# A change to a kernel

A Trainium2 kernel in Tile for eight cores. Each change is traced through the code before it is run; then its result is given, and at the end why.

## The inputs

From the reference program:

~~~python
D_MODEL = 1024
BATCH = 1
SEQ = 256
DEPTH = 2
MIX_W = D_MODEL
GROUP_W = MIX_W // 2
N_EVEN = (DEPTH + 1) // 2
N_ODD = DEPTH // 2
RMS_EPS = 1e-6
D_FF = 2816
HG_HEADS = 4
HG_DK = GROUP_W // HG_HEADS
HG_DV = GROUP_W // HG_HEADS
HG_CHUNK = 32
SC_CH = GROUP_W
CONV_W = 3
ML_HEADS = 4
ML_DH = GROUP_W // ML_HEADS
ML_CHUNK = 64
MB_HEADS = 4
MB_DH = GROUP_W // MB_HEADS
MB_BLOCK = 256
MB_TOPK = 3
MB_QCHUNK = 64
ROPE_THETA = 500000.0
ROPE_DIM = MB_DH // 4
AB_IN = 4 * GROUP_W + 3 * SC_CH
CD_IN = 4 * GROUP_W + 2 * ML_HEADS + 3 * GROUP_W
kernel_name = "hybrid_hgrn2_shortconv_mlstm_moba_macaron"
_drawn_inputs = setup_float32
def setup_float32(seed: int = 0) -> dict:
    key = jax.random.key(0)
    ks = jax.random.split(key, 17)
    def dense(k, shape, fan_in):
        return jax.random.normal(k, shape, jnp.float32) * fan_in ** -0.5
    def gain(k, shape):
        return 1.0 + 0.02 * jax.random.normal(k, shape, jnp.float32)
    gate_bias = jnp.stack([0.1 * jax.random.normal(ks[13], (N_ODD, ML_HEADS), jnp.float32),
                           jnp.linspace(3.0, 6.0, ML_HEADS, dtype=jnp.float32)[None, :]
                           + 0.1 * jax.random.normal(ks[14], (N_ODD, ML_HEADS), jnp.float32)], axis=1)
    return {
        "x": jax.random.normal(ks[0], (BATCH, SEQ, D_MODEL), jnp.float32),
        "ffn_norm": gain(ks[1], (DEPTH, 2, D_MODEL)),
        "ffn_w_in": dense(ks[2], (DEPTH, 2, D_MODEL, 2 * D_FF), D_MODEL),
        "ffn_w_out": dense(ks[3], (DEPTH, 2, D_FF, D_MODEL), D_FF),
        "mix_norm": gain(ks[4], (DEPTH, D_MODEL)),
        "ab_w_in": dense(ks[5], (N_EVEN, D_MODEL, AB_IN), D_MODEL),
        "ab_w_out": dense(ks[6], (N_EVEN, MIX_W, D_MODEL), MIX_W),
        "hgrn_lb_logits": 0.1 * jax.random.normal(ks[7], (DEPTH + 1, HG_HEADS * HG_DK), jnp.float32),
        "hgrn_out_norm": gain(ks[8], (N_EVEN, HG_HEADS, HG_DV)),
        "conv_w": dense(ks[9], (N_EVEN, CONV_W, SC_CH), CONV_W),
        "conv_b": 0.02 * jax.random.normal(ks[10], (N_EVEN, SC_CH), jnp.float32),
        "cd_w_in": dense(ks[11], (N_ODD, D_MODEL, CD_IN), D_MODEL),
        "cd_w_out": dense(ks[12], (N_ODD, MIX_W, D_MODEL), MIX_W),
        "mlstm_gate_bias": gate_bias,
        "mlstm_out_norm": gain(ks[15], (N_ODD, ML_HEADS, ML_DH)),
        "final_norm": gain(ks[16], (D_MODEL,)),
    }
def setup_float32(seed=0):
    import zlib
    import numpy as np
    out = dict(_drawn_inputs(seed))
    spreads = {}
    factors = {'ffn_norm': 3.174,
     'hgrn_lb_logits': 8.0,
     'hgrn_out_norm': 7.911,
     'conv_b': 4.3,
     'mlstm_out_norm': 8.0,
     'final_norm': 2.861}
    for name, (base, spread) in spreads.items():
        noise = np.random.default_rng([zlib.crc32(name.encode()), seed]).standard_normal(out[name].shape)
        drawn = base * np.exp(spread * noise) if base else spread * noise
        out[name] = jnp.asarray(drawn.astype(out[name].dtype))
    for name, factor in factors.items():
        out[name] = (out[name] * factor).astype(out[name].dtype)
    return out
def setup_inputs():
    return {k: jnp.asarray(v).astype(jnp.bfloat16) for k, v in setup_float32(0).items()}
~~~

## The kernel

This version passes the check below. Parts that the changes do not touch are left out, as marked.

~~~python
import math
import numpy as np
import concourse.bass as bass
from concourse import mybir
BF = mybir.dt.bfloat16
F32 = mybir.dt.float32
I32 = mybir.dt.int32
U8 = mybir.dt.uint8
ALU = mybir.AluOpType
ACT = mybir.ActivationFunctionType
AX = mybir.AxisListType
D = 1024
FF = 2816
FS = FF // 8
EPS = 1e-6
# ... lines 16 to 19 left out
def _np_bf16(a):
    import ml_dtypes
    return np.ascontiguousarray(a).astype(ml_dtypes.bfloat16)
def _bc(ap, n, axis):
    u = ap.unsqueeze(axis)
    shape = list(u.shape)
    shape[axis] = n
    return u.to_broadcast(shape) if hasattr(u, "to_broadcast") else u.broadcast_to(shape)
class K:
    pass
def kernel(tc, ins, outs):
# ... lines 31 to 50 stand in the diff
        tc.sbuf_pool(name="work", bufs=2) as sp,
        tc.psum_pool(name="ps", bufs=8) as psp,
    ):
        def psum(dtype=F32, cols=512):
            return psp.tile([128, cols], dtype, name="ps", tag="ps")
        jj, ii = np.meshgrid(np.arange(128), np.arange(128), indexing="ij")
        ident_np = np.eye(128, dtype=np.float32)
        sel_np = (np.arange(128)[:, None] % 16 == np.arange(16)[None, :]).astype(np.float32)
        perm = np.zeros((128, 128), np.float32)
# ... lines 60 to 67 stand in the diff
        sin = np.sin(ang).T.astype(np.float32)
        cs_np = np.concatenate([np.concatenate([cos, cos], 0), np.concatenate([sin, sin], 0)], axis=1)
        maskbig = np.where(jj <= ii, 0.0, 1e9).astype(np.float32)
        cf_np = np.concatenate([ident_np, maskbig], axis=1)
        causal_np = (jj <= ii).astype(np.uint8)
        cb_d = nc.inline_tensor(_np_bf16(cb_np), name="cbf")
# ... lines 74 to 94 stand in the diff
            wo = wp.tile([128, 3, D], BF, name=f"wo{l}{s}")
            src = ffn_w_in[l, s, :, :].rearrange("(c p) n -> p c n", p=128)
            ops = []
            for c0 in range(0, 8, step):
                for g in range(2):
                    ops.append((0.273 * step, lambda c0=c0, g=g: nc.sync.dma_start(
                        out=win[:, c0:c0 + step, g, :], in_=src[:, c0:c0 + step, bass.ds(pid * FS + g * FF, FS)])))
            for m in range(3):
                M = 128 if m < 2 else 96
                ops.append((0.75, lambda m=m, M=M: nc.sync.dma_start(out=wo[0:M, m, :], in_=ffn_w_out[l, s, m * 128:m * 128 + M, :])))
            return (win, wo), ops
        def col_loads(dst, w, spec):
            src = w[0, :, :].rearrange("(c p) n -> p c n", p=128)
            return [(n / 128 * 1.456, lambda d0=d0, s0=s0, n=n: nc.sync.dma_start(out=dst[:, :, d0:d0 + n], in_=src[:, :, bass.ds(s0, n)]))
                    for d0, s0, n in spec]
        def out_loads(dst, w):
            return [(0.38, lambda i=i: nc.sync.dma_start(out=dst[i * 64:(i + 1) * 64, :], in_=w[0, bass.ds(pid * 64 + i * 512, 64), :]))
                    for i in range(2)]
        W = {}
        queue = []
# ... lines 115 to 146 stand in the diff
        queue.append((0.1, lambda: nc.sync.dma_start(
            out=gb[:, 64:128], in_=ins["mlstm_out_norm"][0, bass.ds(hd, 1), bass.ds(par * 64, 64)].to_broadcast([128, 64]))))
        for g in range(2):
# ... lines 150 to 155 stand in the diff
            (640, pid * 64 + 3080, 64), (704, pid * 64 + 1536, 64),
# ... lines 157 to 166 stand in the diff
            credit[0] += us
            if credit[0] < queue[0][0] * 0.5:
                return
            gate = nc.gpsimd.memset(gate_t[0:1, 0:1], 0.0)
            while queue and credit[0] >= queue[0][0] * 0.5:
                d, f = queue.pop(0)
                credit[0] -= d
                tc.add_manual_dep(f().ins, gate.ins.name, mybir.DependencyInfo(mybir.DependencyClass.Sync, mybir.DependencyReason.DATA),
                                  reason="pace the weight loads")
        zer = pp.tile([128, 128], F32, name="zer")
        nc.vector.memset(zer[:], 0.0)
        epsc = pp.tile([128, 1], F32, name="epsc")
        nc.vector.memset(epsc[:], EPS)
        mhalf = pp.tile([128, 1], F32, name="mhalf")
        nc.vector.memset(mhalf[:], -0.5)
        attn_sb = [pp.tile([128, 128], BF, name=f"attn{h}") for h in range(2)]
        ktil = [pp.tile([128, 5, 128], BF, name=f"ktil{h}") for h in range(2)]
        vml = [pp.tile([128, 129], BF, name=f"vml{h}") for h in range(2)]
        zbuf = pp.tile([128, 258], F32, name="zbuf")
# ... lines 186 to 189 left out
        nc.gpsimd.memset(zbuf[:, 0:2], 0.0)
        NB = 6
        ND = 2
        rsb = [[pp.tile([128, D], BF, name=f"rs{b}{h}") for h in range(2)] for b in range(ND)]
        hTb = [[pp.tile([128, 8, 8, 16], BF, name=f"hT{b}{h}") for h in range(2)] for b in range(ND)]
        Rb = [[pp.tile([128, 8, 16], F32, name=f"R{b}{h}") for h in range(2)] for b in range(ND)]
        shared = [t[:] for grp in (rsb, hTb, Rb) for row in grp for t in row]
        rsb, hTb, Rb = rsb * 3, hTb * 3, Rb * 3
        with tc.collective(replica_groups=GROUPS, shared_outs=shared, sems=36) as cc:
            sem_it = iter(cc.sems)
            def bcast(dst, src, **kw):
                s = next(sem_it)
# ... lines 202 to 243 stand in the diff
                    nc.tensor.transpose(pt[:, c * 32:(c + 1) * 32], xown[:, c * 128:(c + 1) * 128], ident[0:32, 0:32])
                for h in range(2):
                    xr = pp.tile([128, 8, 16], F32, name=f"x0{h}")
                    nc.vector.tensor_copy(xr[:], pt[:, 0:256].rearrange("p (c t) -> p c t", c=8)[:, :, h * 16:(h + 1) * 16])
                    xres[h] = xr
            def send_partial(b, h, po):
                part = sp.tile([128, D], BF, name="part")
                nc.scalar.copy(part[:, 0:512], po[0][:])
                nc.vector.tensor_copy(part[:, 512:1024], po[1][:])
                bcast(rsb[b][h][:], part[:], rearrange="R (S t) c -> S (R t) c")
            def ffn_block(b, h, w, scale, gain):
# ... lines 255 to 258 left out
                def mm(m, ps, cs_, gs=(0, 1), o=0):
                    M = sizes[m]
                    for g in gs:
                        for c in cs_:
                            nc.tensor.matmul(ps[0:M, o + g * 128:o + (g + 1) * 128], win[:, c, g, m * 128:m * 128 + M], hT[h][c],
                                             start=(c == 0), stop=(c == 7))
                def act(m, ps, pu=None):
                    M = sizes[m]
                    sgs[m] = sp.tile([128, 128], BF, name="sg")
                    if R[h] is None:
                        nc.scalar.activation(sgs[m][0:M, :], ps[0:M, 0:128], ACT.Silu)
                        gus[m] = (pu or ps)[0:M, 128:256]
                    else:
                        gu = sp.tile([128, 2, 128], F32, name="gu")
                        nc.vector.tensor_tensor(gu[0:M], ps[0:M, 0:256].rearrange("p (g t) -> p g t", g=2), _bc(R[h][0:M, :], 2, 1), ALU.mult)
                        nc.scalar.activation(sgs[m][0:M, :], gu[0:M, 0, :], ACT.Silu)
                        gus[m] = gu[0:M, 1, :]
                def hmul(m):
                    M = sizes[m]
                    nc.vector.tensor_tensor(hid[0:M, m, :], sgs[m][0:M, :], gus[m], ALU.mult)
                if b == 0 and h == 0:
                    pss = [(psum(), psum()) for _ in range(3)]
                    for c0 in range(0, 8, 2):
# ... lines 282 to 287 stand in the diff
                            hmul(m - 1)
                    yield "i"
                else:
                    for m in range(3):
                        ps = psum()
                        mm(m, ps, range(8))
                        act(m, ps)
                        if m:
                            hmul(m - 1)
                        yield f"i{m}"
                hmul(2)
                po = [psum(), psum()]
# ... lines 300 to 304 left out
                yield "o"
                yield from norm_block(b, h, scale, gain)
            def norm_block(b, h, scale, gain):
                ps = psum()
                for c in range(8):
                    nc.tensor.matmul(ps[:, c * 16:(c + 1) * 16], rsb[b][h][:, c * 128:(c + 1) * 128], sel, start=True, stop=True)
                xn = pp.tile([128, 8, 16], F32, name=f"x{b + 1}{h}")
                nc.vector.scalar_tensor_tensor(xn[:].rearrange("p c t -> p (c t)"), ps[:, 0:128], scale,
                                               xres[h][:].rearrange("p c t -> p (c t)"), ALU.mult, ALU.add)
                xg = sp.tile([128, 8, 16], BF, name="xg")
                nc.vector.tensor_tensor(xg[:], xn[:], _bc(gain, 16, 2), ALU.mult)
                bcast(hTb[b][h][:], xg[:], repeat="R p c t -> S p R c t")
                sq = sp.tile([128, 8, 16], BF, name="sq")
                nc.scalar.activation(sq[:], xn[:], ACT.Square)
                xres[h] = xn
# ... lines 320 to 346 stand in the diff
                rc = sp.tile([128, 1], F32, name="rcol")
                nc.vector.tensor_tensor_reduce(out=junk[:], in0=R[h], in1=identf, scale=1.0, scalar=0.0,
                                               op0=ALU.mult, op1=ALU.add, accum_out=rc[:])
                return rc
# ... lines 351 to 359 stand in the diff
            def mix_out(b, h, y, yT, rows, wo):
                pt = psum(BF, 1024)
                nc.tensor.transpose(pt[:, 0:128], y[:], ident)
                nc.vector.tensor_copy(yT[0:rows, :], pt[0:rows, 0:128])
                po = [psum(), psum()]
                for n in range(2):
                    nc.tensor.matmul(po[n][:], yT[:], wo[:, n * 512:(n + 1) * 512], start=True, stop=True)
                send_partial(b, h, po)
            S_sb = pp.tile([128, 128], BF, name="S_sb")
            def mixer_ab(b, h, scale, gain):
# ... lines 370 to 391 stand in the diff
                    nc.vector.tensor_tensor_scan(P[:, s], f[:, s], zer[:, s], 1.0, ALU.mult, ALU.add)
                Ri = sp.tile([128, 128], F32, name="Ri")
                nc.vector.reciprocal(Ri[:], P[:])
                qd = sp.tile([128, 128], BF, name="qd")
                nc.vector.tensor_tensor(qd[:], q[:], P[:], ALU.mult)
                kt = ktil[h]
                flat = kt[:].rearrange("p a b -> p (a b)")
                diag = flat[:, 0:640].rearrange("p (i r) -> p i r", r=160)[:, :, 0:32]
                nc.vector.tensor_tensor(diag, k[:].rearrange("p (i r) -> p i r", r=32), Ri[:].rearrange("p (i r) -> p i r", r=32), ALU.mult)
                v = sp.tile([128, 128], BF, name="vhg")
                nc.scalar.activation(v[:], pig[:, 0:128], ACT.Copy, scale=rc[:])
                gs = sp.tile([128, 64], F32, name="gs")
                nc.scalar.activation(gs[:], pig[:, 128:192], ACT.Silu, scale=rc[:])
                yield "c1"
                pa = psum()
                nc.tensor.matmul(pa[:, 0:32], kt[:, 0, :], qd[:, 0:32], start=True, stop=True)
                for I in range(1, 5 if h == 0 else 4):
                    nc.vector.tensor_scalar(kt[:, I, 0:I * 32], kt[:, I - 1, 0:I * 32], P[:, I * 32 - 1:I * 32], None, ALU.mult)
                    if I < 4:
                        nc.tensor.matmul(pa[:, I * 32:(I + 1) * 32], kt[:, I, :], qd[:, I * 32:(I + 1) * 32], start=True, stop=True)
                po = psum()
                if h == 1:
                    Pf = sp.tile([128, 128], F32, name="Pf")
                    nc.vector.tensor_tensor_scan(Pf[:], f[:], zer[:], 1.0, ALU.mult, ALU.add)
                    qS = sp.tile([128, 128], BF, name="qS")
                    nc.vector.tensor_tensor(qS[:], q[:], Pf[:], ALU.mult)
                    nc.tensor.matmul(po[:, 0:128], qS[:], S_sb[:], start=True, stop=False)
                nc.vector.copy_predicated(attn_sb[h][:], cau[:], pa[:, 0:128])
                nc.tensor.matmul(po[:, 0:128], attn_sb[h][:], v[:], start=(h == 0), stop=True)
                yield "c2"
                ucb = sp.tile([128, 2, 128], F32, name="ucb")
                nc.vector.tensor_tensor(ucb[:], pcv[:, 0:256].rearrange("p (g t) -> p g t", g=2), _bc(R[h], 2, 1), ALU.mult)
                z = zbuf[64:128, 2 + h * 128:2 + h * 128 + 128]
# ... lines 425 to 435 stand in the diff
                nc.vector.tensor_tensor(gsg[:], gs[:], gbf[:, 0:64], ALU.mult)
                yield "cv"
                jk = sp.tile([128, 128], F32, name="jk")
                ss = sp.tile([128, 4], F32, name="ssm")
                nc.scalar.activation(jk[:], po[:, 0:128], ACT.Square, scale=1.0 / math.sqrt(128.0), accum_out=ss[:, 0:1])
                nc.gpsimd.tensor_scalar(ss[:, 1:2], ss[:, 0:1], EPS, None, ALU.add)
                nc.gpsimd.tensor_tensor(ss[:, 2:3], ss[:, 1:2], mhalf[:], ALU.pow)
                y = sp.tile([128, 128], BF, name="y")
                nc.gpsimd.memset(y[:, 64:128], 0.0)
                nc.vector.scalar_tensor_tensor(y[:, 0:64], po[:, 0:64], ss[:, 2:3], gsg[:], ALU.mult, ALU.mult)
                yield "n"
                mix_out(b, h, y, yT, 64, wabo)
                yield "o"
                if h == 0:
                    ptk = psum(BF, 1024)
                    nc.tensor.transpose(ptk[:, 0:128], kt[:, 4, :], ident)
                    kE = sp.tile([128, 128], BF, name="kE")
                    nc.scalar.copy(kE[:], ptk[:, 0:128])
                    pS = psum()
                    nc.tensor.matmul(pS[:, 0:128], kE[:], v[:], start=True, stop=True)
                    nc.scalar.copy(S_sb[:], pS[:, 0:128])
                    yield "st"
                yield from norm_block(b, h, scale, gain)
            kqm = [pp.tile([128, 2, 128], BF, name=f"kqm{h}") for h in range(2)]
            kqb = [pp.tile([128, 2, 128], BF, name=f"kqb{h}") for h in range(2)]
            vmb = [pp.tile([128, 64], BF, name=f"vmb{h}") for h in range(2)]
            gat = [pp.tile([128, 7, 128], F32, name=f"gat{h}") for h in range(2)]
            acol = [pp.tile([128, 4], F32, name=f"acol{h}") for h in range(2)]
# ... lines 464 to 469 stand in the diff
                    nc.gpsimd.tensor_copy(wgr[:, :, g, :], wg8[:, :, bass.ds(ghd + g * 4, 1)].to_broadcast([128, 8, 128]))
            def mixer_cd(b, h, scale, gain):
                pg, pm, pb, pv = psum(), psum(), psum(), psum()
                for g in (1, 0):
                    for c in range(8):
# ... lines 475 to 480 stand in the diff
                ax = sp.tile([128, 128], F32, name="ax")
                nc.scalar.activation(ax[:], G[:, 1, :], ACT.Abs, bias=bf_)
                ex = sp.tile([128, 128], F32, name="ex")
                nc.scalar.activation(ex[:], ax[:], ACT.Exp, scale=-1.0)
                lx = sp.tile([128, 128], F32, name="lx")
# ... lines 486 to 501 stand in the diff
                nc.vector.tensor_tensor(t2[:], pr[0:32, 0:256].rearrange("p (g t) -> p g t", g=2), _bc(sinT[:, h * 128:(h + 1) * 128], 2, 1), ALU.mult)
                nc.vector.tensor_tensor(kb[0:32], t1[:], t2[:], ALU.add)
                yield "p3"
                nc.vector.tensor_tensor(G[:, 2, :], mn[:], lx[:], ALU.subtract)
                prevB = 0.0 if h == 0 else gat[0][:, 3, 127:128]
                prevM = 0.0 if h == 0 else gat[0][:, 5, 127:128]
                nc.vector.tensor_tensor_scan(G[:, 3, :], G[:, 2, :], zer[:], prevB, ALU.add, ALU.add)
                nc.vector.scalar_tensor_tensor(G[:, 4, :], G[:, 0, :], bi, G[:, 3, :], ALU.add, ALU.subtract)
                nc.vector.tensor_tensor_scan(G[:, 5, :], G[:, 4, :], G[:, 4, :], prevM, ALU.max, ALU.max)
                nc.vector.tensor_tensor(G[:, 6, :], G[:, 3, :], G[:, 5, :], ALU.add)
                jk = sp.tile([128, 128], F32, name="junkd")
                nc.vector.tensor_tensor_reduce(out=jk[:], in0=G[:, 4, :], in1=identf, scale=1.0, scalar=0.0,
                                               op0=ALU.mult, op1=ALU.add, accum_out=acol[h][:, 0:1])
                jk2 = sp.tile([128, 128], F32, name="junkd")
                nc.vector.tensor_tensor_reduce(out=jk2[:], in0=G[:, 6, :], in1=identf, scale=1.0, scalar=0.0,
                                               op0=ALU.mult, op1=ALU.add, accum_out=acol[h][:, 1:2])
                em = sp.tile([128, 1], F32, name="em")
                nc.scalar.activation(em[:], acol[h][:, 1:2], ACT.Exp, scale=-1.0)
                yield "g"
                psS = psum()
# ... lines 522 to 525 left out
                nc.tensor.matmul(psS[:, o0:o0 + 128], ident, mneg, start=False, stop=True)
                nk = (h + 1) * 128
                mx = sp.tile([128, 4], F32, name="mx")
                nc.vector.reduce_max(mx[:, 0:1], psS[:, 0:nk], axis=AX.X, negate=True)
                nc.vector.tensor_scalar(mx[:, 1:2], mx[:, 0:1], SC, None, ALU.mult)
                Pm = sp.tile([128, 256], BF, name="Pm")
                nc.scalar.activation(Pm[:, 0:nk], psS[:, 0:nk], ACT.Exp, scale=SC, bias=mx[:, 1:2], accum_out=mx[:, 2:3])
                km = kqm[h]
                nc.vector.scalar_tensor_tensor(km[:, 0, :], pm[:, 0:128], SC, R[h], ALU.mult, ALU.mult)
                nc.vector.tensor_tensor(km[:, 1, :], pm[:, 128:256], R[h], ALU.mult)
                nc.scalar.activation(vml[h][:, 0:128], pv[:, 0:128], ACT.Copy, scale=rc[:])
                nc.scalar.activation(vmb[h][:], pv[:, 128:192], ACT.Copy, scale=rc[:])
                oc = sp.tile([128, 64], F32, name="oc")
                nc.vector.tensor_scalar(oc[:], pv[:, 192:256], rc[:], -80.0, ALU.mult, ALU.max)
                so = sp.tile([128, 3, 64], F32, name="so")
                nc.scalar.activation(so[:, 0, :], oc[:], ACT.Exp, scale=-1.0)
                nc.scalar.activation(so[:, 1, :], so[:, 0, :], ACT.Ln, bias=1.0)
                nc.scalar.activation(so[:, 2, :], so[:, 1, :], ACT.Exp, scale=-1.0)
                sgo = sp.tile([128, 64], F32, name="sgo")
                nc.gpsimd.tensor_tensor(sgo[:], so[:, 2, :], gbf[:, 64:128], ALU.mult)
                yield "m1"
                psm = psum()
                for j in range(h + 1):
                    nc.tensor.matmul(psm[:, j * 128:(j + 1) * 128], kqm[j][:, 1, :], km[:, 0, :], start=True, stop=True)
                ptp = psum(BF, 1024)
                for j in range(h + 1):
                    nc.tensor.transpose(ptp[:, j * 128:(j + 1) * 128], Pm[:, j * 128:(j + 1) * 128], ident)
                dds = []
                for j in range(h + 1):
# ... lines 555 to 559 left out
                    dds.append(dd)
                Es = []
                for j in range(h + 1):
                    E = sp.tile([128, 128], F32, name="E")
                    nc.scalar.activation(E[:], dds[j][:], ACT.Exp, scale=-1.0)
                    Es.append(E)
# ... lines 566 to 568 left out
                pn = psum()
# ... lines 570 to 573 left out
                pob = psum()
# ... lines 575 to 578 left out
                yield "m2"
                dn = sp.tile([128, 8], F32, name="dn")
                jk3 = sp.tile([128, 128], F32, name="jk")
                nc.scalar.activation(jk3[:], pn[:, 0:128], ACT.Square, scale=1.0 / math.sqrt(128.0), accum_out=dn[:, 4:5])
# ... lines 583 to 586 left out
                nc.vector.scalar_tensor_tensor(dn[:, 5:6], dn[:, 3:4], EPS, dn[:, 4:5], ALU.mult, ALU.add)
                nc.gpsimd.tensor_tensor(dn[:, 6:7], dn[:, 5:6], mhalf[:], ALU.pow)
                nc.vector.scalar_tensor_tensor(y[:, 0:64], pn[:, 0:64], dn[:, 6:7], sgo[:], ALU.mult, ALU.mult)
                yield "x"
                yT = sp.tile([128, 128], BF, name="yT")
                mix_out(b, h, y, yT, 128, wcdo)
                yield "o"
                yield from norm_block(b, h, scale, gain)
            def final(h):
                rc = rcol(h)
                pt = psum(BF, 1024)
                hc = sp.tile([128, 8, 8, 16], BF, name="hc")
                nc.vector.tensor_copy(hc[:], hTb[5][h][:].rearrange("p r c t -> p c r t"))
                for c in range(8):
                    nc.tensor.transpose(pt[:, c * 128:(c + 1) * 128], hc[:, c, :, :].rearrange("p r t -> p (r t)"), ident)
                ot = sp.tile([128, D], BF, name="ot", tag="big")
                nc.scalar.activation(ot[:, 0:512], pt[:, 0:512], ACT.Copy, scale=rc[:])
# ... lines 604 to 628 stand in the diff
                    assert got == what, (tok, got)
            for c in chains.values():
                assert next(c, None) is None
            assert not queue
~~~

## The check

Each version is built for the chip and then run in the instruction-level simulator with its race detector on. The run must end, and the outputs must be finite and agree with the reference within bounds. A version can fail by a data race, a semaphore race, a deadlock, NaN or inf, wrong values, a read of memory that it has not written, or a refusal by the build. The simulator fills memory that was never written with NaN and refuses most reads of bytes that still belong to an earlier tile. Tile gives a tile its slot at its first write; tiles of one tag take their slots in the order in which the code first writes them, while other ready work may be reordered; a deadlock over slots is found when the kernel is built. The race detector takes semaphore waits and drains, with what follows from them, as order. Queue order serves between TensorE's matmuls and transposes, except in the row-tile case below; on another engine it does not order a compute instruction's write after an earlier compute instruction's read, whatever the distance. It also counts as data races, when nothing orders them, two engines on one PSUM bank and 32-partition quadrant, reads included; two matmuls from different row tiles of one tiling mode into one bank and quadrant; and two Pool instructions in which different Q7 cores both read or both write the same 16 partitions, the cores being counted from each operand's start partition. A wait on an engine's compute instruction covers its earlier compute instructions. Most reads of SBUF or PSUM bytes last written under another tensor's name are refused, padding included.

## Change 1, to the kernel above

~~~diff
--- before.py
+++ after.py
@@ -31,20 +31,17 @@
     with tc.manual_schedule():
         _kernel(tc, ins, outs)
 SCRIPT = """
-A.n0 A.i L.3 B.n0 B.i0 A.o L.1.5 B.i1 B.i2 A.s L.1.5 B.o L.1.5 A.r L.0.7
-A.p1 A.p2 B.s L.1.5 B.r L.0.7 A.c1 B.p1 B.p2 A.c2 A.cv A.n A.o L.2.2 A.st B.c1 B.c2 A.s L.1.5 A.r L.0.7 B.cv B.n B.o L.2.2
-A.i0 A.i1 B.s L.1.5 A.i2 B.r L.0.7 A.o L.2.2 B.i0 B.i1 A.s L.1.5 B.i2 A.r L.0.7 B.o L.2.2
-A.i0 A.i1 B.s L.1.5 A.i2 B.r L.0.7 A.o L.2.2 B.i0 B.i1 A.s L.1.5 B.i2 A.r L.0.7 B.o L.2.2
-A.p1 A.p2 A.p3 B.s L.1.5 B.r L.0.7 A.g A.m1 B.p1 B.p2 B.p3 A.m2 A.x A.o L.2.2 B.g B.m1 A.s L.1.5 A.r L.0.7 B.m2 B.x B.o L.2.2
-A.i0 A.i1 B.s A.i2 B.r A.o L.20 B.i0 B.i1 A.s B.i2 A.r B.o
+X.warm A.n0 A.ia B.n0 A.i L.1.5 B.i0 A.o L.1.5 X.own X.late B.i1 B.i2 A.s L.1.5 B.o L.1.5 A.r L.1.5
+A.pa A.pb B.s L.1.5 A.pd A.c1 B.r L.0.7 B.pa A.c2 B.pb A.cv A.n B.pd B.c1 A.o L.1.5 A.st B.c2 B.cv A.s L.1.5 B.n A.r L.1.5 A.i0 B.o L.1.5
+A.i1 B.s L.1.5 A.i2 B.r L.0.7 A.o L.1.5 B.i0 B.i1 A.s L.1.5 B.i2 A.r L.0.7 B.o L.1.5
+A.i0 A.i1 B.s L.1.5 A.i2 B.r L.0.7 A.o L.1.5 B.i0 X.cd B.i1 A.s L.1.5 B.i2 A.r L.0.7 B.o L.1.5 X.lnexp
+A.pa A.pb B.s L.1.5 A.pd B.r L.0.7 A.p3 A.g A.m1 B.pa A.m2 B.pb A.x B.pd A.o L.1.5 B.p3 B.g B.m1 A.s L.1.5 B.m2 A.r L.1.5 B.x X.silu A.i0 B.o L.1.5
+A.i1 B.s A.i2 B.r A.o L.20 B.i0 B.i1 A.s B.i2 A.r B.o
 A.f B.s B.r B.f
 """
 def _kernel(tc, ins, outs):
     nc = tc.nc
     out = outs[0]
-    pid = nc.partition_id()
-    hd = pid // 2
-    par = pid % 2
     with (
         tc.sbuf_pool(name="wts", bufs=1) as wp,
         tc.sbuf_pool(name="per", bufs=1) as pp,
@@ -60,8 +57,11 @@
         for p in range(16):
             perm[p + 16, p] = -1.0
             perm[p, p + 16] = 1.0
+        eps_np = np.zeros((128, 16), np.float32)
+        eps_np[0] = _np_bf16(np.float32(EPS * D)).astype(np.float32)
+        eps_np[1] = np.float32(EPS * D) - eps_np[0]
         maskneg = np.where(ii <= jj, 0.0, -1e30).astype(np.float32)
-        cb_np = np.concatenate([ident_np, sel_np, perm, maskneg, np.full((128, 128), 1.0 / D, np.float32)], axis=1)
+        cb_np = np.concatenate([ident_np, sel_np, perm, maskneg, np.full((128, 128), 1.0 / D, np.float32), eps_np], axis=1)
         inv = np.float32(500000.0) ** (-np.arange(16, dtype=np.float32) * np.float32(2.0) / np.float32(32))
         ang = np.arange(256, dtype=np.float32)[:, None] * inv[None, :]
         cos = np.cos(ang).T.astype(np.float32)
@@ -74,21 +74,32 @@
         cs_d = nc.inline_tensor(cs_np, name="csn")
         cf_d = nc.inline_tensor(cf_np, name="cff")
         cu_d = nc.inline_tensor(causal_np, name="cau")
-        cb = pp.tile([128, 528], BF, name="cb")
+        cb = pp.tile([128, 544], BF, name="cb")
         ident, sel = cb[:, 0:128], cb[:, 128:144]
         permT, mneg, ones_d = cb[:, 144:272], cb[:, 272:400], cb[:, 400:528]
+        epsr = cb[:, 528:544]
         cs = pp.tile([32, 512], F32, name="cs")
         cosT, sinT = cs[:, 0:256], cs[:, 256:512]
         cf = pp.tile([128, 256], F32, name="cf")
         identf, mbig = cf[:, 0:128], cf[:, 128:256]
         cau = pp.tile([128, 128], U8, name="cau")
         x = ins["x"]
-        stg = pp.tile([128, 128], BF, name="stg")
-        nc.vector.memset(stg[:], 0.0)
         xin = [pp.tile([128, D], BF, name=f"xin{h}") for h in range(2)]
         nc.sync.dma_start(out=xin[0][:], in_=x[0, 0:128, :])
         nc.scalar.dma_start(out=cb[:], in_=cb_d[:, :])
-        nc.sync.dma_start(out=stg[0:32, :], in_=ins["ffn_norm"][:, :, :].rearrange("l s (c p) -> (l s c) p", p=128))
+        stg = pp.tile([56, 128], BF, name="stg")
+        stl = pp.tile([7, 128], BF, name="stl")
+        nc.scalar.dma_start(out=stg[0:32, :], in_=ins["ffn_norm"][:, :, :].rearrange("l s (c p) -> (l s c) p", p=128))
+        nc.scalar.dma_start(out=stg[32:48, :], in_=ins["mix_norm"][:, :].rearrange("l (c p) -> (l c) p", p=128))
+        nc.scalar.dma_start(out=stg[48:56, :], in_=ins["final_norm"][:].rearrange("(c p) -> c p", p=128))
+        nc.vector.memset(stl[:], 0.0)
+        apid = nc.scalar.partition_id()
+        nc.scalar.dma_start(out=stl[0:3, :], in_=ins["hgrn_lb_logits"][:, bass.ds((apid // 2) * 128, 128)])
+        nc.scalar.dma_start(out=stl[3:6, 64:128], in_=ins["conv_w"][0, :, bass.ds(apid * 64, 64)])
+        nc.scalar.dma_start(out=stl[6:7, 64:128], in_=ins["conv_b"][:, bass.ds(apid * 64, 64)])
+        pid = nc.sync.partition_id()
+        hd = pid // 2
+        par = pid % 2
         ffn_w_in, ffn_w_out = ins["ffn_w_in"], ins["ffn_w_out"]
         def ffn_loads(l, s, step=4):
             win = wp.tile([128, 8, 2, FS], BF, name=f"win{l}{s}")
@@ -115,32 +126,30 @@
         W[(0, 0)], ops0 = ffn_loads(0, 0, 2)
         for _, f in ops0[:4]:
             f()
-        nc.scalar.dma_start(out=xin[1][:], in_=x[0, 128:256, :])
+        nc.sync.dma_start(out=xin[1][:], in_=x[0, 128:256, :])
         for _, f in ops0[4:]:
             f()
-        nc.sync.dma_start(out=stg[32:48, :], in_=ins["mix_norm"][:, :].rearrange("l (c p) -> (l c) p", p=128))
-        nc.sync.dma_start(out=stg[48:56, :], in_=ins["final_norm"][:].rearrange("(c p) -> c p", p=128))
-        nc.sync.dma_start(out=stg[56:59, :], in_=ins["hgrn_lb_logits"][:, bass.ds(hd * 128, 128)])
-        nc.sync.dma_start(out=stg[59:62, 64:128], in_=ins["conv_w"][0, :, bass.ds(pid * 64, 64)])
-        nc.sync.dma_start(out=stg[62:63, 64:128], in_=ins["conv_b"][:, bass.ds(pid * 64, 64)])
         xown = pp.tile([32, D], BF, name="xown")
         for h in range(2):
             nc.sync.dma_start(out=xown[h * 16:(h + 1) * 16, :], in_=x[0, bass.ds(pid * 16 + h * 128, 16), :])
         gb = pp.tile([128, 130], BF, name="gb")
         nc.sync.dma_start(out=gb[:, 0:64], in_=ins["hgrn_out_norm"][0, bass.ds(hd, 1), bass.ds(par * 64, 64)].to_broadcast([128, 64]))
-        nc.scalar.dma_start(out=cau[:], in_=cu_d[:, :])
-        nc.scalar.dma_start(out=cf[:], in_=cf_d[:, :])
         wab = wp.tile([128, 8, 640], BF, name="wab")
         queue += col_loads(wab, ins["ab_w_in"], [
             (128, hd * 128 + 512, 128), (0, hd * 128, 128),
             (448, pid * 64 + 1024, 64), (512, hd * 128 + (1 - par) * 64 + 1024, 64), (576, pid * 64 + 1536, 64),
             (256, pid * 64 + 3072, 64), (320, pid * 64 + 2560, 64), (384, pid * 64 + 2048, 64)])
+        queue.insert(2, (0.36, lambda: nc.sync.dma_start(out=cf[:, 0:128], in_=cf_d[:, 0:128])))
+        queue.insert(3, (0.1, lambda: nc.sync.dma_start(out=cau[:], in_=cu_d[:, :])))
         wabo = wp.tile([128, D], BF, name="wabo")
         queue += out_loads(wabo, ins["ab_w_out"])
+        n_ab = len(queue)
         W[(0, 1)], o = ffn_loads(0, 1)
         queue += o
+        n_01 = len(queue)
         W[(1, 0)], o = ffn_loads(1, 0)
         queue += o
+        n_10 = len(queue)
         wcd = wp.tile([128, 8, 768], BF, name="wcd")
         wg8 = wp.tile([128, 8, 8], BF, name="wg8")
         queue.append((0.5, lambda: nc.sync.dma_start(out=wg8[:], in_=ins["cd_w_in"][0, :, 2048:2056].rearrange("(c p) n -> p c n", p=128))))
@@ -150,6 +159,7 @@
             queue.append((0.06, lambda g=g: nc.sync.dma_start(
                 out=gb[:, 128 + g:129 + g], in_=ins["mlstm_gate_bias"][0, g:g + 1, bass.ds(hd, 1)].to_broadcast([128, 1]))))
         queue.append((0.2, lambda: nc.sync.dma_start(out=cs[:], in_=cs_d[:, :])))
+        queue.append((0.36, lambda: nc.sync.dma_start(out=cf[:, 128:256], in_=cf_d[:, 128:256])))
         queue += col_loads(wcd, ins["cd_w_in"], [
             (256, hd * 128 + 2056, 128), (384, hd * 128 + 2568, 128),
             (512, pid * 64 + 1024, 64), (576, hd * 128 + (1 - par) * 64 + 1024, 64),
@@ -157,10 +167,17 @@
             (0, hd * 128, 128), (128, hd * 128 + 512, 128)])
         wcdo = wp.tile([128, D], BF, name="wcdo")
         queue += out_loads(wcdo, ins["cd_w_out"])
+        n_cd = len(queue)
         W[(1, 1)], o = ffn_loads(1, 1)
         queue += o
+        warm_t = pp.tile([128, 128], BF, name="warm_t")
+        nc.vector.memset(warm_t[:], 0.0)
         gate_t = pp.tile([1, 8], F32, name="gate_t")
         credit = [0.0]
+        def require(n):
+            while total - len(queue) < n:
+                queue.pop(0)[1]()
+        total = len(queue)
         def release(us):
             if not queue:
                 return
@@ -202,42 +219,49 @@
                 inc = cc.remote_dma_broadcast_einops(dst, src, remote_sem=s, **kw)
                 cc.wait_inc(s, inc, acquire=[dst])
             gcol = pp.tile([128, 64], F32, name="gcol")
-            def gain_columns(cols=slice(0, 32)):
+            gcl = pp.tile([128, 8], F32, name="gcl")
+            def gain_columns():
                 pt = psum(BF, 1024)
-                nc.tensor.transpose(pt[:, 0:128], stg[:], ident)
-                nc.vector.tensor_copy(gcol[:, cols], pt[:, cols])
+                nc.tensor.transpose(pt[:, 0:56], stg[:], ident[0:56, 0:56])
+                nc.vector.tensor_copy(gcol[:, 0:56], pt[:, 0:56])
+                pt = psum(BF, 1024)
+                nc.tensor.transpose(pt[:, 0:7], stl[:], ident[0:7, 0:7])
+                nc.vector.tensor_copy(gcl[:, 0:7], pt[:, 0:7])
+                nc.vector.reduce_max(lbx[:, 0:1], gcl[:, 0:3], axis=AX.X, negate=True)
             def gains(idx):
                 return gcol[:, idx * 8:(idx + 1) * 8]
             gbf = pp.tile([128, 130], F32, name="gbf")
             lbx = pp.tile([128, 16], F32, name="lbx")
             def late_consts():
-                gain_columns(slice(32, 64))
-                L = gcol[:, 56:59]
-                nc.vector.reduce_max(lbx[:, 0:1], L, axis=AX.X, negate=True)
-                nc.scalar.activation(lbx[:, 1:4], L, ACT.Exp, bias=lbx[:, 0:1], accum_out=lbx[:, 4:5])
                 nc.vector.reciprocal(lbx[:, 5:6], lbx[:, 4:5])
                 nc.vector.tensor_tensor(lbx[:, 6:7], lbx[:, 1:2], lbx[:, 5:6], ALU.mult)
                 nc.vector.tensor_scalar(lbx[:, 7:8], lbx[:, 6:7], -0.5, 0.5, ALU.mult, ALU.add)
                 nc.vector.tensor_scalar(lbx[:, 8:9], lbx[:, 6:7], 0.5, 0.5, ALU.mult, ALU.add)
                 nc.vector.tensor_scalar(lbx[:, 9:10], lbx[:, 7:8], -1.0, None, ALU.mult)
-                nc.vector.tensor_copy(lbx[:, 10:11], lbx[:, 7:8])
                 nc.vector.tensor_copy(gbf[:, 0:64], gb[:, 0:64])
             hT, R, xres = [None, None], [None, None], [None, None]
+            sq0 = [pp.tile([128, 4], F32, name=f"ss0{h}") for h in range(2)]
+            junk0 = [sp.tile([128, D], BF, name=f"junk0{h}", tag="big") for h in range(2)]
+            def initial_stats():
+                nc.scalar.activation(junk0[0][:], xin[0][:], ACT.Square, scale=1.0 / 32.0, accum_out=sq0[0][:, 0:1])
+                nc.scalar.activation(junk0[1][:], xin[1][:], ACT.Square, scale=1.0 / 32.0, accum_out=sq0[1][:, 0:1])
+                gain_columns()
+                nc.scalar.activation(lbx[:, 1:4], gcl[:, 0:3], ACT.Exp, bias=lbx[:, 0:1], accum_out=lbx[:, 4:5])
+                nc.scalar.preload_act_table_set("silu_and_others")
             def initial(h):
-                ss = sp.tile([128, 4], F32, name="ss0")
-                junk = sp.tile([128, D], BF, name="junk0", tag="big")
-                nc.scalar.activation(junk[:], xin[h][:], ACT.Square, scale=1.0 / 32.0, accum_out=ss[:, 0:1])
+                ss, junk = sq0[h], junk0[h]
                 nc.gpsimd.tensor_scalar(ss[:, 1:2], ss[:, 0:1], EPS, None, ALU.add)
                 nc.gpsimd.tensor_tensor(ss[:, 2:3], ss[:, 1:2], mhalf[:], ALU.pow)
                 nc.vector.tensor_scalar(junk[:], xin[h][:], ss[:, 2:3], None, ALU.mult)
                 pt = psum(BF, 1024)
                 for c in range(8):
                     nc.tensor.transpose(pt[:, c * 128:(c + 1) * 128], junk[:, c * 128:(c + 1) * 128], ident)
-                if h == 0:
-                    gain_columns()
-                h0 = pp.tile([128, 8, 128], BF, name=f"h0{h}")
-                nc.vector.tensor_tensor(h0[:], pt[:].rearrange("p (c t) -> p c t", c=8), _bc(gains(0), 128, 2), ALU.mult)
-                hT[h] = [h0[:, c, :] for c in range(8)]
+                hT[h] = []
+                for c0 in range(0, 8, 2):
+                    h0 = pp.tile([128, 2, 128], BF, name=f"h0{h}{c0}")
+                    nc.vector.tensor_tensor(h0[:], pt[:, c0 * 128:c0 * 128 + 256].rearrange("p (c t) -> p c t", c=2),
+                                            _bc(gains(0)[:, c0:c0 + 2], 128, 2), ALU.mult)
+                    hT[h] += [h0[:, 0, :], h0[:, 1, :]]
             def own_rows():
                 pt = psum(BF, 1024)
                 for c in range(8):
@@ -282,6 +306,8 @@
                         for m in range(3):
                             for g in range(2):
                                 mm(m, pss[m][g], range(c0, c0 + 2), (g,))
+                        if c0 == 2:
+                            yield "ia"
                     for m in range(3):
                         act(m, *pss[m])
                         if m:
@@ -320,27 +346,36 @@
                 hT[h] = [hTb[b][h][:, :, c, :] for c in range(8)]
                 yield "s"
                 pv = psum()
+                nc.tensor.matmul(pv[:, 0:16], ones_d, epsr, start=True, stop=False)
                 for c in range(8):
-                    nc.tensor.matmul(pv[:, 0:16], ones_d, sq[:, c, :], start=(c == 0), stop=(c == 7))
-                v = sp.tile([128, 16], F32, name="v")
-                nc.vector.tensor_scalar(v[:], pv[:, 0:16], EPS, None, ALU.add)
-                r = rsqrt_newton(v, 16)
+                    nc.tensor.matmul(pv[:, 0:16], ones_d, sq[:, c, :], start=False, stop=(c == 7))
+                r = rsqrt(pv[:, 0:16], (b, h) in ((0, 1), (3, 1)))
                 bcast(Rb[b][h][:], r[:], repeat="R p t -> S p R t")
                 R[h] = Rb[b][h][:].rearrange("p r t -> p (r t)")
                 yield "r"
-            def rsqrt_newton(v, n):
-                r = sp.tile([128, n], F32, name="nr0")
-                nc.vector.tensor_scalar(r[:].bitcast(I32), v[:].bitcast(I32), -0.5, float(0x5F3759DF), ALU.mult, ALU.add)
-                for it in range(2):
-                    a = sp.tile([128, n], F32, name="nra")
-                    nc.gpsimd.tensor_tensor(a[:], r[:], r[:], ALU.mult)
-                    bb = sp.tile([128, n], F32, name="nrb")
-                    nc.gpsimd.tensor_tensor(bb[:], a[:], v[:], ALU.mult)
-                    cc_ = sp.tile([128, n], F32, name="nrc")
-                    nc.gpsimd.tensor_scalar(cc_[:], bb[:], -0.5, 1.5, ALU.mult, ALU.add)
-                    r2 = sp.tile([128, n], F32, name=f"nr{it + 1}")
-                    nc.gpsimd.tensor_tensor(r2[:], cc_[:], r[:], ALU.mult)
-                    r = r2
+            def rsqrt(v, on_pool):
+                n = 16
+                r0 = sp.tile([128, n], F32, name="nr0")
+                nc.vector.tensor_scalar(r0[:].bitcast(I32), v.bitcast(I32), -0.5, float(0x5F3759DF), ALU.mult, ALU.add)
+                K0, K1, K2 = 0.6127941085140428, -2.0433116606707884, 1.876612925211116
+                a = sp.tile([128, n], F32, name="nra")
+                u = sp.tile([128, n], F32, name="nru")
+                w = sp.tile([128, n], F32, name="nrw")
+                r = sp.tile([128, n], F32, name="nr1")
+                if on_pool:
+                    vs = sp.tile([128, n], F32, name="nrv")
+                    nc.vector.tensor_scalar(vs[:], v, K0, None, ALU.mult)
+                    nc.gpsimd.tensor_tensor(a[:], r0[:], r0[:], ALU.mult)
+                    nc.gpsimd.tensor_tensor(u[:], a[:], vs[:], ALU.mult)
+                    nc.gpsimd.tensor_scalar(w[:], u[:], K1, None, ALU.add)
+                    nc.gpsimd.tensor_tensor(a[:], w[:], u[:], ALU.mult)
+                    nc.gpsimd.tensor_scalar(w[:], a[:], K2, None, ALU.add)
+                    nc.gpsimd.tensor_tensor(r[:], w[:], r0[:], ALU.mult)
+                else:
+                    nc.vector.scalar_tensor_tensor(a[:], r0[:], K0, r0[:], ALU.mult, ALU.mult)
+                    nc.vector.tensor_tensor(u[:], a[:], v, ALU.mult)
+                    nc.vector.scalar_tensor_tensor(w[:], u[:], K1, u[:], ALU.add, ALU.mult)
+                    nc.vector.scalar_tensor_tensor(r[:], w[:], K2, r0[:], ALU.add, ALU.mult)
                 return r
             def rcol(h):
                 junk = sp.tile([128, 128], F32, name="junkd")
@@ -351,9 +386,11 @@
             def feat(h, w, col, ps, slot):
                 for c in range(8):
                     nc.tensor.matmul(ps[:, slot * 128:(slot + 1) * 128], w[:, c, col:col + 128], hT[h][c], start=(c == 0), stop=(c == 7))
-            def toks(b, h, w, col, n, ps):
+            def token_major(b, h):
                 hc = sp.tile([128, 8, 8, 16], BF, name="hc")
                 nc.vector.tensor_copy(hc[:], hTb[b - 1][h][:].rearrange("p r c t -> p c r t"))
+                return hc
+            def toks(hc, w, col, n, ps):
                 for c in range(8):
                     nc.tensor.matmul(ps[:, 0:n], hc[:, c, :, :].rearrange("p r t -> p (r t)"), w[:, c, col:col + n],
                                      start=(c == 0), stop=(c == 7))
@@ -370,22 +407,24 @@
                 pqf, pcv, pig = psum(), psum(), psum()
                 feat(h, wab, 128, pqf, 1)
                 feat(h, wab, 0, pqf, 0)
-                rc = rcol(h)
+                yield "pa"
+                hc = token_major(b, h)
+                toks(hc, wab, 448, 192, pig)
+                feat(h, wab, 256, pcv, 0)
+                feat(h, wab, 320, pcv, 1)
+                yield "pb"
                 qf = sp.tile([128, 2, 128], F32, name="qf")
                 nc.vector.tensor_tensor(qf[:], pqf[:, 0:256].rearrange("p (g t) -> p g t", g=2), _bc(R[h], 2, 1), ALU.mult)
                 th = sp.tile([128, 128], F32, name="th")
                 nc.scalar.activation(th[:], qf[:, 1, :], ACT.Tanh, scale=0.5)
                 q = sp.tile([128, 128], F32, name="q")
                 nc.scalar.activation(q[:], qf[:, 0, :], ACT.Silu)
-                yield "p1"
-                toks(b, h, wab, 448, 192, pig)
-                feat(h, wab, 256, pcv, 0)
-                feat(h, wab, 320, pcv, 1)
-                yield "p2"
+                rc = rcol(h)
+                yield "pd"
                 f = sp.tile([128, 128], F32, name="f")
                 k = sp.tile([128, 128], F32, name="k")
                 nc.vector.tensor_scalar(f[:], th[:], lbx[:, 7:8], lbx[:, 8:9], ALU.mult, ALU.add)
-                nc.scalar.activation(k[:], th[:], ACT.Identity, scale=lbx[:, 9:10], bias=lbx[:, 10:11])
+                nc.scalar.activation(k[:], th[:], ACT.Identity, scale=lbx[:, 9:10], bias=lbx[:, 7:8])
                 P = sp.tile([128, 128], F32, name="P")
                 for ch in range(4):
                     s = slice(ch * 32, ch * 32 + 32)
@@ -425,11 +464,11 @@
                 nc.vector.tensor_tensor(z, ucb[0:64, 0, :], ucb[0:64, 1, :], ALU.mult)
                 y0 = sp.tile([128, 128], F32, name="y0")
                 c = slice(64, 128)
-                nc.scalar.activation(y0[c, :], z, ACT.Identity, scale=gcol[c, 61:62], bias=gcol[c, 62:63])
+                nc.scalar.activation(y0[c, :], z, ACT.Identity, scale=gcl[c, 5:6], bias=gcl[c, 6:7])
                 y1 = sp.tile([128, 128], F32, name="y1")
-                nc.vector.scalar_tensor_tensor(y1[c, :], zbuf[c, 1 + h * 128:129 + h * 128], gcol[c, 60:61], y0[c, :], ALU.mult, ALU.add)
+                nc.vector.scalar_tensor_tensor(y1[c, :], zbuf[c, 1 + h * 128:129 + h * 128], gcl[c, 4:5], y0[c, :], ALU.mult, ALU.add)
                 y2 = sp.tile([128, 128], F32, name="y2")
-                nc.vector.scalar_tensor_tensor(y2[c, :], zbuf[c, h * 128:128 + h * 128], gcol[c, 59:60], y1[c, :], ALU.mult, ALU.add)
+                nc.vector.scalar_tensor_tensor(y2[c, :], zbuf[c, h * 128:128 + h * 128], gcl[c, 3:4], y1[c, :], ALU.mult, ALU.add)
                 yT = sp.tile([128, 128], BF, name="yT")
                 nc.vector.tensor_tensor(yT[c, :], y2[c, :], ucb[c, 1, :], ALU.mult)
                 gsg = sp.tile([128, 64], F32, name="gsg")
@@ -464,6 +503,7 @@
             wgr = pp.tile([128, 8, 2, 128], BF, name="wgr")
             SC = 128.0 ** -0.5
             def prep_cd():
+                require(n_10 + 4)
                 nc.vector.tensor_copy(gbf[:, 64:130], gb[:, 64:130])
                 ghd = nc.gpsimd.partition_id() // 2
                 for g in range(2):
@@ -475,6 +515,12 @@
                         nc.tensor.matmul(pg[:, g * 128:(g + 1) * 128], wgr[:, c, g, :], hT[h][c], start=(c == 0), stop=(c == 7))
                 feat(h, wcd, 256, pb, 0)
                 feat(h, wcd, 384, pb, 1)
+                yield "pa"
+                hc = token_major(b, h)
+                toks(hc, wcd, 512, 256, pv)
+                feat(h, wcd, 0, pm, 0)
+                feat(h, wcd, 128, pm, 1)
+                yield "pb"
                 G = gat[h]
                 nc.vector.tensor_tensor(G[:, 0:2, :], pg[:, 0:256].rearrange("p (g t) -> p g t", g=2), _bc(R[h], 2, 1), ALU.mult)
                 bi, bf_ = gbf[:, 128:129], gbf[:, 129:130]
@@ -486,16 +532,12 @@
                 nc.scalar.activation(lx[:], ex[:], ACT.Ln, bias=1.0)
                 mn = sp.tile([128, 128], F32, name="mn")
                 nc.vector.tensor_scalar(mn[:], G[:, 1, :], bf_, 0.0, ALU.add, ALU.min)
-                yield "p1"
                 kb = kqb[h]
                 nc.vector.tensor_tensor(kb[:], pb[:, 0:256].rearrange("p (g t) -> p g t", g=2), _bc(R[h], 2, 1), ALU.mult)
-                toks(b, h, wcd, 512, 256, pv)
                 rc = rcol(h)
-                yield "p2"
+                yield "pd"
                 pr = psum()
                 nc.tensor.matmul(pr[:, 0:256], permT, kb[:].rearrange("p g t -> p (g t)"), start=True, stop=True)
-                feat(h, wcd, 0, pm, 0)
-                feat(h, wcd, 128, pm, 1)
                 t1 = sp.tile([32, 2, 128], F32, name="t1")
                 t2 = sp.tile([32, 2, 128], F32, name="t2")
                 nc.vector.tensor_tensor(t1[:], kb[0:32], _bc(cosT[:, h * 128:(h + 1) * 128], 2, 1), ALU.mult)
@@ -604,25 +646,34 @@
                 nc.vector.tensor_scalar(ot[:, 512:1024], pt[:, 512:1024], rc[:], None, ALU.mult)
                 nc.sync.dma_start(out=out[0, h * 128:(h + 1) * 128, :], in_=ot[:])
                 yield "f"
+            def warm(n=56):
+                wt = psum()
+                for _ in range(n):
+                    nc.tensor.matmul(wt[:, 0:128], warm_t[:], warm_t[:], start=True, stop=True)
             def chain(h):
+                if h == 0:
+                    initial_stats()
                 initial(h)
-                if h == 1:
-                    own_rows()
-                    late_consts()
                 yield "n0"
                 yield from ffn_block(0, h, W[(0, 0)], 0.5, gains(4))
+                require(n_ab)
                 yield from mixer_ab(1, h, 1.0, gains(1))
+                require(n_01)
                 yield from ffn_block(2, h, W[(0, 1)], 0.5, gains(2))
-                if h == 0:
-                    prep_cd()
+                require(n_10)
                 yield from ffn_block(3, h, W[(1, 0)], 0.5, gains(5))
+                require(n_cd)
                 yield from mixer_cd(4, h, 1.0, gains(3))
+                require(total)
                 yield from ffn_block(5, h, W[(1, 1)], 0.5, gains(6))
                 yield from final(h)
             chains = {"A": chain(0), "B": chain(1)}
             for tok in SCRIPT.split():
                 who, what = tok.split(".", 1)
-                if who == "L":
+                if who == "X":
+                    {"own": own_rows, "late": late_consts, "cd": prep_cd, "lnexp": lambda: nc.scalar.preload_act_table_set("natural_log_exp_and_others"),
+                     "silu": lambda: nc.scalar.preload_act_table_set("silu_and_others"), "warm": warm}[what]()
+                elif who == "L":
                     release(float(what))
                 else:
                     got = next(chains[who])
~~~

### Trace

1. Hunks in order.
- SCRIPT is reordered, with new tokens `ia`, `pa`, `pb`, `pd` and `X.*`; `pid` is taken later, on sync.
- `eps_np` adds 16 columns and `cb` becomes 544 wide, with `epsr`.
- `stg` shrinks to 56 rows and new `stl` [7,128] is loaded on the scalar queue with `apid`.
- `xin[1]` moves to sync; `cf` is split in two queue entries and `cau` becomes one; marks `n_ab`, `n_01`, `n_10`, `n_cd` are set.
- `warm_t`, `require` and `total` are added.
- `gcl` is added; `gain_columns`, `late_consts`, `initial_stats` and `initial` change, with `sq0`, `junk0` (tag `big`) and split `h0`.
- `rsqrt` replaces `rsqrt_newton`; EPS enters through a matmul.
- `token_major`/`toks` split; both mixers yield at new points; conv columns move to `gcl`.
- `warm`, `chain` and the `X` dispatch change.

2. `cb` width: 128+16+128+128+128+16 = 544, so `epsr = cb[:, 528:544]` is the last block. `ones_d` holds 1/1024; rows 0 and 1 of `eps_np` hold the bf16 part and residue of EPS·1024, so the matmul yields EPS. It starts the group (`start=True`), and eight follow with `start=False`. All write the same 16 columns; the bits that the first sets make the rest add.

3. Is the new `rsqrt` right? With r0²v = 1: u = 0.6128, u + K1 = -1.4305, product -0.8766, plus K2 gives 1.0000. It is one tuned step on the same seed. `a*v` has one PSUM operand, within the Trainium skill's PSUM page limit of one PSUM tensor input per Vector instruction. On the Pool branch Vector first makes `vs` in SBUF and Pool reads only `a`, `u`, `w`, `r0`, `vs`, so Pool never touches PSUM. Its second writes of `a` and `w` follow a read-after-write chain (u reads a, w reads u, a reads w), and each link is a tracked dependency. All start at partition 0, so a core meets only its own 16 partitions.

4. `stl`: `nc.vector.memset(stl[:], 0.0)` covers all seven rows before the DMAs write rows 0:3 and columns 64:128 of rows 3:6 and 6:7; nothing unwritten reaches the transpose. `stg` rows 0:32, 32:48, 48:56 are all loaded. Seven bf16 columns are odd: the Trainium skill's PSUM page says a last slot without a partner is paired with zero. That touches column 7, and only `pt[:, 0:7]` is read. The two transposes (K = 56 and K = 7) use separate PSUM tiles, so they do not meet in one bank.

5. Index move: old 59..61 were conv_w rows 0..2 and 62 was the bias. New 3,4,5 and 6 match: `gcl[c, 5:6]` with z, 4 with one step back, 3 with two. The lb columns are 0:3. `gains(6)` reads 48:56, inside the 56 columns written. `lbx[:, 7:8]` replaces its former copy in column 10.

6. Who uses `pid`? All printed uses are in `nc.sync` DMAs; the scalar DMAs use `apid`, and `prep_cd` uses `nc.gpsimd.partition_id()`. No engine is left holding a foreign register in the printed lines.

7. Can weights be read before their DMA is issued? `require(n_ab)` runs when A leaves `r` for `pa`; it pops until `total - len(queue)` reaches n_ab, which includes `wab`, `cf[:, 0:128]`, `cau`, `wabo`. `require(n_cd)` covers `cs`, `mbig`, `wcd`. `X.cd` uses `n_10 + 4`: `wg8`, the mlstm norm and two gate biases are exactly four. `require(total)` empties the queue for the last assertion.

8. Token order. A: n0 ia i o s r, pa pb pd c1 c2 cv n o st s r, three-step ffn blocks, then pa pb pd p3 g m1 m2 x o s r: the script agrees. `X.own` sets `xres` before A.s. `X.late` fills `lbx[:, 7:10]` before A.c1. `S_sb` is written in A.st and read by code after B's `yield "c1"`, thus in token B.c2, which follows A.st. A.cv writes `zbuf` before B.cv reads its tail. `gat[0]` is filled in A.g, before B.g.

9. PSUM, eight banks: does the order close a cycle?
- Start: warm 0, gains 1 and 2, A's pt 3, the six `pss` 4–9, B's pt 10. During `ia` six are live and B.n0 makes seven. Tile 11 (B.i0) needs an old bank, long drained. `pss[2][1]` stays until A.o's `hmul(2)`, while tile 17 (A.s) would be its ring successor, and A.o precedes it.
- Mixer ab: pqfA, pigA, pcvA, B.s, B.r, pqfB, paA, poA, pigB, pcvB; pigB would take pqfA's bank, freed in A.pd, and pcvB that of pigA, freed in A.c1. The peak is five to six.
- Mixer cd: after A.m1 none of A's are left; B.pa has two, A.m2 adds four printed tiles, B.pb after m2 makes six. A.x precedes B.m1's `psS`. Some m2 lines are left out, but no printed tile exceeds eight. It closes.

10. Work tags, two slots. `sg`/`gu`: A holds its last until A.o; B.i0 takes the second slot; A.o precedes B.i1 in row 1, and precedes B.i0 in the later rows. `big`: `junk0[0]`, `junk0[1]`, then the two `ot`; both junks end in the n0 tokens. `hc` lives inside one token. `rcol`, `yT`, `vhg`, `th`, `lx`, `mn` have one per chain.

11. Shared buffers with ND = 2: does the reorder break reuse? `hTb[b]` is overwritten in norm block b+2, after partials of b+2 from every core. Each core's partial follows its readers of hT[b]: in the mixers all `feat` and `toks` matmuls, and the `token_major` copy, feed `y` or `yT`, and in the ffn blocks the `mm` matmuls feed `hid`. `R` readers (qf, rcol, ucb, G, kb, km, and `gu` in the ffn blocks) feed the same. A.st reads only `kt` and `v`. The 36 semaphores match 6·2·3 broadcasts.

12. Warm-up: `warm_t` is cleared first and `wt` is never read. `initial_stats` writes `lbx[:, 0:1]` on Vector before ScalarE's Exp uses it as bias. The Trainium skill does not say anything about a table preload call; its ScalarE page says the back end puts a load before every activation that needs one, so a preload cannot leave a wrong table. SBUF growth is under half a KiB per partition.

13. Weighing: no step reached a failure. The riskiest new access is B's read of `S_sb` with A.st moved later, closed by the `yield "c1"` that places it in B.c2. The residual doubt is in unprinted lines and the odd seven-column transpose. The forecast is that it passes.

Verdict before the run: it passes the check (chance of passing: 82 in 100).

### Result

The version passed the check.

## Why change 1 passed

A near version read memory that it had not written, or went out of bounds:

~~~text
concourse.bass_interp.WorkerFailure: Worker process crashed during simulation: 1 (exit code 1), 2 (exit code 1), 3 (exit code 1), 4 (exit code 1), 5 (exit code 1), 6 (exit code 1), 7 (exit code 1), 8 (exit code 1)
Worker 1 raised RuntimeError: Attempt to read data for sbuf tensor wcd_154 (id: 24) accessed memory that's uninitialized
(The other workers' errors are in this exception's `raised`, and on stderr.)
~~~

From that version to this one:

~~~diff
--- before.py
+++ after.py
@@ -144,8 +144,11 @@
         wabo = wp.tile([128, D], BF, name="wabo")
         queue += out_loads(wabo, ins["ab_w_out"])
+        n_ab = len(queue)
         W[(0, 1)], o = ffn_loads(0, 1)
         queue += o
+        n_01 = len(queue)
         W[(1, 0)], o = ffn_loads(1, 0)
         queue += o
+        n_10 = len(queue)
         wcd = wp.tile([128, 8, 768], BF, name="wcd")
         wg8 = wp.tile([128, 8, 8], BF, name="wg8")
@@ -165,4 +168,5 @@
         wcdo = wp.tile([128, D], BF, name="wcdo")
         queue += out_loads(wcdo, ins["cd_w_out"])
+        n_cd = len(queue)
         W[(1, 1)], o = ffn_loads(1, 1)
         queue += o
@@ -171,4 +175,8 @@
         gate_t = pp.tile([1, 8], F32, name="gate_t")
         credit = [0.0]
+        def require(n):
+            while total - len(queue) < n:
+                queue.pop(0)[1]()
+        total = len(queue)
         def release(us):
             if not queue:
@@ -496,4 +504,5 @@
             SC = 128.0 ** -0.5
             def prep_cd():
+                require(n_10 + 4)
                 nc.vector.tensor_copy(gbf[:, 64:130], gb[:, 64:130])
                 ghd = nc.gpsimd.partition_id() // 2
@@ -648,8 +657,13 @@
                 yield "n0"
                 yield from ffn_block(0, h, W[(0, 0)], 0.5, gains(4))
+                require(n_ab)
                 yield from mixer_ab(1, h, 1.0, gains(1))
+                require(n_01)
                 yield from ffn_block(2, h, W[(0, 1)], 0.5, gains(2))
+                require(n_10)
                 yield from ffn_block(3, h, W[(1, 0)], 0.5, gains(5))
+                require(n_cd)
                 yield from mixer_cd(4, h, 1.0, gains(3))
+                require(total)
                 yield from ffn_block(5, h, W[(1, 1)], 0.5, gains(6))
                 yield from final(h)
~~~

The place most likely to break is the paced weight queue. The loads in `queue` are issued only when `release` or `require` pops them, and the `L` credits in the script were changed while three loads (the two `cf` halves and `cau`) were added to it. A consumer written before its load is issued has no writer to depend on, so it reads bytes that nobody has written.

The lines that keep it right are `while total - len(queue) < n: queue.pop(0)[1]()` and the calls before each consumer. `require(n_cd)` stands in `chain` after `ffn_block(3, ...)` and before `mixer_cd(4, ...)`, and `n_cd` is taken after both `col_loads(wcd, ...)` and `out_loads(wcdo, ...)`. Every `wcd` load is therefore issued before `feat(h, wcd, 256, pb, 0)`.

The near version differs only by lacking these marks and calls. Its run stopped at "sbuf tensor wcd_154 ... accessed memory that's uninitialized", which is such a read. The message names the tensor and not the instruction. By the printed credits, 30.5 is released before A.pa, while the last `wcd` load (columns 128:256) is popped only at about 31.02, so the read is `feat(h, wcd, 128, pm, 1)` in A.pb. The deciding rule comes from the code (order of issue) and from the message (unwritten SBUF is refused).

The trace in hindsight. Step 7 decided it: it asked whether weights can be read before their DMA is issued, and its counts hold (`wg8`, the mlstm norm and two gate biases are four entries, so `n_10 + 4` is right).

Step 9 is right at "A.x precedes B.m1's `psS`": `psS = psum()` follows `yield "g"`, so it runs in B.m1 after A.x. Its "B.pb after m2 makes six" holds only if `psm` and `ptp` are already drained, which the printed lines do not show; with them, A's four printed tiles (`psm`, `ptp`, `pn`, `pob`) and B's `pg`, `pb`, `pv`, `pm` are eight, still within the eight banks. The pass settles the doubt over a slot deadlock.

Step 13's doubt over the seven-column transpose is settled for the simulator only; on a chip, not run.

To carry over. When a change alters the pacing of queued weight loads, check that every consumer is preceded in program order by a forced issue of all the loads it reads, since credit alone does not guarantee it.
